# A change to a kernel

A Trainium2 kernel in raw Bass. Each change is traced through the code before it is run; then its result is given, and at the end why.

## The inputs

From the reference program:

~~~python
D_MODEL = 2048
BATCH = 1
SEQ = 256
DEPTH = 2
EXPAND = 2
D_INNER = EXPAND * D_MODEL
PLE_DIM = 256
N_MIXERS = 2
POOL_WINDOWS = (2, 4, 8, 16)
N_POOL_GROUPS = len(POOL_WINDOWS)
POOL_GROUP_DIM = D_INNER // N_POOL_GROUPS
LRU_HEADS = 16
LRU_BLOCK = D_INNER // LRU_HEADS
CONV_WIDTH = 4
LRU_C = 8.0
RMS_EPS = 1e-6
N_POOL_LAYERS = (DEPTH + 1) // 2
N_LRU_LAYERS = DEPTH // 2
MLA_HEADS = 8
MLA_NOPE = 128
MLA_ROPE = 64
MLA_QK = MLA_NOPE + MLA_ROPE
MLA_V = 128
MLA_Q_RANK = 512
MLA_KV_RANK = 512
MLA_WIDTH = MLA_HEADS * MLA_V
ROPE_THETA = 10000.0
Q_BLOCK = 128
SGU_GROUPS = 8
SGU_CHUNK = 128
SGU_WIDTH = 1024
SGU_GROUP_DIM = SGU_WIDTH // SGU_GROUPS
GLA_HEADS = 4
GLA_DK = 128
GLA_DV = 256
GLA_GATE_RANK = 16
GLA_TAU = 16.0
GLA_CHUNK = 128
GLA_WIDTH = GLA_HEADS * GLA_DV
N_BRANCH = 3
BRANCH_WIDTH = 1024
EPS = 1e-6
IN_COLS = sum(IN_SIZES)
IN_SPLITS = tuple(int(c) for c in np.cumsum(IN_SIZES)[:-1])
_drawn_inputs = setup_inputs
def setup_inputs(seed=0):
    out = dict(first_inputs(seed))
    for name, value in second_inputs(seed + 1).items():
        if name != "x":
            out[name + "_2"] = value
    return out
def setup_inputs(seed=0):
    import zlib
    import numpy as np
    out = dict(_drawn_inputs(seed))
    spreads = {}
    factors = {'conv_b': 3.203,
     'lru_ba': 8.0,
     'lru_bx': 8.0,
     'g_ple_in': 3.72,
     'norm_g_2': 8.0,
     'mla_cq_norm_2': 8.0,
     'mla_ckv_norm_2': 8.0,
     'mla_w_uq_2': 3.654,
     'mla_q_norm_2': 8.0,
     'mla_k_norm_2': 8.0,
     'sgu_v_norm_2': 8.0,
     'sgu_b_s_2': 8.0,
     'gla_w_a2_2': 5.455,
     'gla_b_a_2': 8.0,
     'gla_o_norm_2': 8.0}
    for name, (base, spread) in spreads.items():
        noise = np.random.default_rng([zlib.crc32(name.encode()), seed]).standard_normal(out[name].shape)
        drawn = base * np.exp(spread * noise) if base else spread * noise
        out[name] = __import__('jax').numpy.asarray(drawn.astype(out[name].dtype))
    for name, factor in factors.items():
        out[name] = (out[name] * factor).astype(out[name].dtype)
    return out
~~~

## The kernel

This version passes the check below. Parts that the changes do not touch are left out, as marked.

~~~python
from contextlib import ExitStack
import numpy as np
import concourse.bass as bass
from concourse import mybir
P = 128
HALF = P // 2
T = 256
D = 2048
DI = 4096
ND = D // P
NI = DI // P
PLE = 256
NP_ = PLE // P
UNIT_TILES = 8
UNIT = UNIT_TILES * P
SLOTS = 4
LOOKAHEAD = SLOTS - 1
# ... lines 18 to 20 left out
CHUNKS = ((0, 1), (1, 2), (2, 4), (4, 8), (8, 12), (12, 16))
# ... lines 22 to 26 left out
LATE_SUMS = (1, 2, 3, 4)
MIX_ORDER = (2, 1, 0)
LRU_BANKS = 6
# ... lines 30 to 36 stand in the diff
EPS = 1e-6
POOL_WINDOWS = (2, 4, 8, 16)
PAD = 16
TAPS = 4
HEADS = 16
A_HEADS, NOPE, ROPE, RANK = 8, 128, 64, 512
# ... lines 43 to 53 left out
class Product:
    def __init__(self, depth, operand):
        self.depth, self.operand = depth, operand
class Stage:
    def __init__(self, name, products, turns, readers):
        self.name, self.products, self.turns, self.readers = name, products, turns, readers
# ... lines 60 to 65 left out
        self.units = tile // UNIT_TILES
        self.width = len(products)
# ... lines 68 to 71 left out
        self.fed = name in FED
        self.by_rows = self.fed
        self.by_token = name in BY_TOKEN
    def bank(self, i, j):
        if self.fed and i < 2:
            return WIDE_BANKS[j]
# ... lines 78 to 84 stand in the diff
    def last_unit(self, i, j):
        whole = self.by_token or self.by_rows and i == 0
        return self.units - 1 if whole else self.products[j].last_unit
# ... lines 88 to 130 left out
def build(nc, weights, x_in, x_first_in, p_in, channels, inv_counts, tables, positions, w_a2, w_s, b_s, x_scratch,
          out):
    with ExitStack() as ctx:
# ... lines 134 to 138 left out
        w_hi = sb("w_hi", [P, SLOTS, UNIT], F32R)
        w_lo = sb("w_lo", [P, SLOTS, UNIT], F32R)
        sb("xs_offset", [P, 112])
        xs = sb("xs", [P, ND, 2 * T], F32R)
# ... lines 143 to 151 left out
        power = sb("power", [P, 6])
        ones_col, eps_col, eps4_col, eps128_col = (power[:, 2:3], power[:, 3:4], power[:, 1:2],
                                                   power[:, 4:5])
        chan = sb("chan", [P, N_CHANNELS])
        with ExitStack() as temps:
            taps_in = sb("taps_in", [P, 2, PAD + T], F32, temps)
            p_raw = sb("p_raw", [P, NP_, T], F32, temps)
# ... lines 159 to 168 left out
        def place(name, at, shape, dt=F32):
            with ExitStack() as over:
                if at:
                    sb(f"under_{name}", [P, int(at * 256)], F32, over)
                return sb(name, shape, dt, over)[:]
        inner, wide = place("inner", 0, [P, NI, 2 * T], F32R), place("wide", 64, [P, NI, T])
        o_buf, x_buf = wide[:, 0:ND, :], wide[:, ND:NI, :]
        gated = place("gated", 0, [P, ND, T])
        win, inv_count = place("win", 96, [P, 6, PAD + T]), place("inv_count", 103, [P, 4, PAD])
# ... lines 178 to 183 stand in the diff
        g_x, g_e = place("g_x", 16, [P, 4, T]), place("g_e", 20, [P, 4, T])
        g_d = [place("g_d0", 16, [P, 4, T]), place("g_d1", 20, [P, 4, T])]
        b_cum, g_q = place("b_cum", 24, [P, 4, T]), place("g_q", 28, [P, 4, T])
# ... lines 187 to 217 left out
        pm = ctx.enter_context(nc.psum_tensor("pm", [P, 3, 2 * T], F32))
        raw_in = [sem(f"raw_in{s}") for s in range(SLOTS)]
        hi_done, lo_done, pe_mark = sem("hi_done"), sem("lo_done"), sem("pe_mark")
        dve_read, act_read = sem("dve_read"), sem("act_read")
        act_ready, res_ready = sem("act_ready"), sem("res_ready")
# ... lines 223 to 227 left out
        p_loaded, p_hi, p_ready = sem("p_loaded"), sem("p_hi"), sem("p_ready")
        x_updated, x_hi, x_sq, xs_ready = sem("x_updated"), sem("x_hi"), sem("x_sq"), sem("xs_ready")
# ... lines 230 to 253 left out
        row_spread, row_copied = sem("row_spread"), sem("row_copied")
# ... lines 255 to 269 left out
        def stage(name, products, turns, signals, count=None, readers=None):
            s = Stage(name, products, turns, readers or "D" * len(products))
            s.layer = layer
            s.counts = {}
            s.signals, s.count = signals, count or turns * len(products)
            s.n_banks = {"lru": LRU_BANKS, "squared": ALL_BANKS, "plain": ALL_BANKS}.get(name, BANKS)
            s.by_rows = s.fed or name == "wo" or name == "squared" and layer == 1
            stages.append(s)
        for layer in range(2):
# ... lines 279 to 283 left out
            else:
                stage("conv", [Product(ND, from_xs) for _ in range(4)], NI // 4, "t q p")
                lru = []
                for h in range(4):
                    lru += [Product(2, lambda turn, k, h=h: inner[:, turn * 8 + 2 * h + k, :])
                            for _ in range(4)] + [Product(ND, from_xs) for _ in range(2)]
# ... lines 290 to 299 stand in the diff
            stage("gqk", four(), 2, "")
            stage("rope_k", [Product(ND, from_xs)], 1, "")
            stage("gv", by_token(ND, from_xs), 2, "")
# ... lines 303 to 319 left out
        unit0 = bank0 = mark0 = 0
# ... lines 321 to 354 left out
        def used_before(s, i, u):
            if u:
                return used(s, i, u - 1)
            return used(s, i - 1, s.units - 1) if i else s.mark0
        def product_end(s, i, j):
            p = s.products[j]
            if s.by_token:
                return i * len(s.marks) + (s.mark0 + len(s.marks))
            if s.fed and i < 2:
                return s.mark0 + 2 * len(s.marks)
            if s.by_rows and i == 0:
                return s.mark0 + len(s.marks)
            return i * len(s.marks) + (s.mark0 + s.marks_to(p.first_tile + p.depth))
# ... lines 368 to 370 left out
        READ = {"D": dve_read, "A": act_read}
        def read_of(s, i, j):
            e = s.readers[j]
            return READ[e], i * s.readers.count(e) + (s.read0[e] + s.readers[:j + 1].count(e))
# ... lines 375 to 381 stand in the diff
        def occupant(s, i, j):
            n, b = stages.index(s), s.bank(i, j)
            while True:
                j -= 1
                if j < 0:
                    i, j = i - 1, s.width - 1
                if i < 0:
                    n -= 1
                    if n < 0:
                        return None
                    s = stages[n]
                    i, j = s.turns - 1, s.width - 1
                if s.bank(i, j) == b:
                    return s, i, j
# ... lines 396 to 428 left out
        def _(sp):
# ... lines 430 to 443 left out
            for s in stages:
                def turn(i):
# ... lines 446 to 456 left out
        def _(pe):
            def products(s, i, ready, after, side):
                tile = 0
                for j, p in enumerate(s.products):
                    bank = product_bank(s, i, j)
                    held = occupant(s, i, j)
# ... lines 463 to 465 left out
                    while k < p.depth:
                        u, c = divmod(p.first_tile + k, UNIT_TILES)
                        n = min(p.depth - k, UNIT_TILES - c)
                        slot = (s.unit0 + u) % SLOTS
# ... lines 470 to 634 left out
            def keep_warm(count):
                for _ in range(count):
                    nc.tensor.matmul(pm[:, 0, 0:P], mean_d[:, :], mean_d[:, :], start=True, stop=True)
# ... lines 638 to 788 left out
            def attention_output(c, h):
# ... lines 790 to 794 left out
                nc.tensor.matmul(pm[:, 2, P:T], v1, probs_t[:, T:T + P], start=False, stop=True,
                                 skip_group_check=True).then_inc(att_o, 1)
            def attention(c):
# ... lines 798 to 812 left out
                for h in range(A_HEADS + 2):
                    yield 79 + 3 * h
                    if h < A_HEADS:
                        attention_scores(c, h)
                    if h >= 2:
# ... lines 818 to 823 stand in the diff
            pe.wait_ge(consts_ready, 1)
# ... lines 825 to 830 stand in the diff
                        pe.wait_ge(att_done, A_HEADS)
                    fed_turn(s, feeds, "ple" if s.name == "gate" else "enter")
# ... lines 833 to 844 left out
                elif s.name == "plain":
                    def ready(j, k):
                        if j == 0:
                            pe.wait_ge(p_ready, l * NP_ + k + 1)
# ... lines 849 to 857 left out
                if s.name in ("uq", "uk"):
                    pe.wait_ge(res_ready, ends[l, "latent"]["q"])
                for i in range(2 if s.fed else 1 if s.by_rows else 0, s.turns):
# ... lines 861 to 863 left out
                    if s.name == "pooled":
                        pe.wait_ge(tile_split, i * 8 + 8)
                    elif s.name == "lru":
# ... lines 867 to 892 stand in the diff
        @block.scalar
        def _(sc):
            def split_hi(n, slot, free):
                if n >= n_units:
                    return
                sc.wait_ge(raw_in[slot], (n - slot) * 4 + 16)
                wait(sc, pe_mark, free)
                nc.scalar.activation(w_hi[:, slot, :], raw[:, slot, :], ACT.Copy).then_inc(hi_done, 1)
            def hi_tiles(f, gain, chunk):
                k0, k1 = CHUNKS[chunk]
                if f == 0:
                    sc.wait_ge(x_first[chunk], 16)
# ... lines 905 to 911 stand in the diff
            def fetch_x(b):
                k0, k1 = CHUNKS[b]
                sc.dma_start(x_buf[:, k0:k1, :], x_in[:, k0:k1, :]).then_inc(x_first[b], 16)
            def squares(f, b):
                if f == 5 and b >= 2:
# ... lines 917 to 922 stand in the diff
            def fed_turn(s, f, gain):
                def split(u):
                    n_ = s.unit0 + u + LOOKAHEAD
                    split_hi(n_, n_ % SLOTS, used_before(s, u // s.units, u % s.units))
                if f == 0:
# ... lines 928 to 930 left out
                    for first_, (ready_, made) in enumerate(((raw_half, half_hi), (raw_in[0], hi_done))):
                        w = slice(first_ * UNIT // 2, (first_ + 1) * UNIT // 2)
                        sc.wait_ge(ready_, 16)
                        nc.scalar.activation(w_hi[:, 0, w], raw[:, 0, w], ACT.Copy).then_inc(made, 1)
# ... lines 935 to 960 left out
                    sc.wait_ge(chan_in, 16)
                elif f < 5:
# ... lines 963 to 968 stand in the diff
                    if s.name == "gate":
                        split(2)
                        hi_tiles(f, gain, 3)
# ... lines 972 to 996 left out
            def root(l, which, width=D, eps=eps_col):
                q = norms[l, which]
                sc.wait_ge(ms_ready, q + 1)
                wait(sc, rstd_ready, q)
                nc.scalar.activation(rms[:], ms_bank[:, 0:T], ACT.Sqrt, scale=D / width,
                                     bias=eps).then_inc(root_ready, 1)
            def gate_root(l):
                q = norms[l, "gate"]
# ... lines 1005 to 1012 stand in the diff
                    .then_inc(scaled, 1)
            def rope_tables():
# ... lines 1015 to 1066 left out
            def attention(c):
# ... lines 1068 to 1097 left out
                for h in range(A_HEADS + 2):
                    g = c * A_HEADS + h
                    if h >= 2:
                        yield 80 + 3 * h
                        sc.wait_ge(att_o, g - 1)
                        nc.scalar.activation(q_buf[:, h - 2, :], pm[:, 2, 0:T], ACT.Copy).then_inc(att_done, 1)
                    yield 81 + 3 * h if h else 80
                    if 1 <= h <= A_HEADS:
                        sc.wait_ge(att_turned, g)
                        nc.scalar.activation(probs_t[:], pm[:, 1, 0:3 * P], ACT.Copy).then_inc(att_pt, 1)
# ... lines 1108 to 1120 left out
            sc.wait_ge(mean_made, 1)
            nc.scalar.activation(power[:, 5:6], mean_d[:, 0:1], ACT.Copy)
            feeds = gelus = 0
# ... lines 1124 to 1129 stand in the diff
                        for m in (ND - 2, ND - 1):
                            scale_gated(feeds // 2 - 1, m)
                    fed_turn(s, feeds, f"g_pre{l}" if l < 2 and s.name != "gate" else f"g_ple_in{l}" if l < 2 else
# ... lines 1133 to 1143 left out
                if s.name == "gqk":
                    sc.wait_ge(pe_mark, s.mark0)
# ... lines 1146 to 1166 left out
                def head_root(i, h):
# ... lines 1168 to 1170 left out
                    nc.scalar.activation(m_, m_, ACT.Sqrt, scale=1.0 / 16).then_inc(lru_root, 1)
                def turn(i):
                    for u in range(s.units):
                        n_ = s.unit0 + u + LOOKAHEAD
# ... lines 1175 to 1177 left out
                        if s.name == "lru":
# ... lines 1179 to 1183 left out
                                    for j in range(2):
                                        tanh_z(*((i, h - 1) if h else (i - 1, 3)), j)
                            elif q == 2:
# ... lines 1187 to 1201 stand in the diff
                            if s.name == "squared":
                                sc.wait_ge(pe_mark, product_end(s, i_, j))
                                wait(sc, pool_done, m + (s.base["p"] - 3))
                                nc.scalar.activation(o_buf[:, m, :], product_bank(s, i_, j), ACT.Copy,
                                                     scale=col(f"g_post{l}", m))
                                nc.scalar.activation(val[:, j, :], product_bank(s, i_, j), ACT.Square)\
                                    .then_inc(act_read, 1)
# ... lines 1209 to 1211 left out
                            if s.name == "latent":
                                sc.wait_ge(*read_of(s, i_, j))
# ... lines 1214 to 1218 left out
                            if s.name == "mix_gate":
                                sc.wait_ge(pe_mark, product_end(s, i_, j))
# ... lines 1221 to 1227 left out
                                nc.scalar.activation(gate_of(j), product_bank(s, i_, j), ACT.Tanh,
                                                     scale=tok_half[:, j:j + 1]).then_inc(act_read, 1)
# ... lines 1230 to 1238 left out
                            if s.name in ("silu", "za", "zc", "zb"):
                                sc.wait_ge(*read_of(s, i_, j))
# ... lines 1241 to 1247 left out
                        if s.name == "squared" and l and i == 0 and u == 0:
                            for j in range(2):
                                tanh_z(HEADS // 4 - 1, 3, j)
# ... lines 1251 to 1266 stand in the diff
                        if s.name == "uq" and u in (2, 4):
                            gelu_tanh(1 + u // 2)
                        if s.name == "gv" and l == 2 and i == 1 and u == 4:
# ... lines 1270 to 1284 left out
                def tanh_z(i, h, j):
                    z = i * 8 + 2 * h + j
                    sc.wait_ge(*read_of(named[1, "lru"], i, 6 * h + 4 + j))
# ... lines 1288 to 1320 left out
        def _(ve):
            link = lambda ins: dve_chain.link(ve, ins)
            def split_lo(n, slot):
                if n >= n_units:
                    return
                ve.wait_ge(hi_done, n + 1)
                nc.vector.tensor_tensor(w_lo[:, slot, :], raw[:, slot, :], w_hi[:, slot, :].bitcast(F32),
                                        ALU.subtract).then_inc(lo_done, 1)
            def product(s, i, j):
                ve.wait_ge(pe_mark, product_end(s, i, j))
                return product_bank(s, i, j)
# ... lines 1332 to 1339 left out
            def update(f, chunk):
                k0, k1 = CHUNKS[chunk]
                o_ = o_buf[:, k0:k1, :]
                if f in (2, 4):
                    ve.wait_ge(scaled, (f // 2 - 1) * ND + k1)
                link(nc.vector.tensor_tensor(o_, o_, rstd_r[:, None, :].broadcast_to([P, k1 - k0, T]), ALU.mult))
                nc.vector.tensor_tensor(x_buf[:, k0:k1, :], x_buf[:, k0:k1, :], o_, ALU.add)\
                    .then_inc(x_updated, 1)
            def lead_tile(f):
                x_, t_, hi = lead[:, 0, :], lead[:, 1, :], xs[:, 0, 0:T]
                ve.wait_ge(lead_ready, f)
                ve.wait_ge(row_spread, f // 2)
                link(nc.vector.tensor_tensor(t_, t_, ms_bank[:, 0:T], ALU.mult))
                nc.vector.tensor_tensor(hi, x_, t_, ALU.add).then_inc(x_hi, 1)
                link(nc.vector.tensor_tensor(x_, x_, t_, ALU.add))
                ve.wait_ge(x_hi, f * ND + 1)
                nc.vector.tensor_tensor(xs[:, 0, T:2 * T], x_, hi.bitcast(F32), ALU.subtract).then_inc(xs_ready, 1)
            def lows(f, gain, chunk):
                for k in range(*CHUNKS[chunk]):
                    ve.wait_ge(x_hi, f * ND + k + 1)
                    nc.vector.scalar_tensor_tensor(
                        out=xs[:, k, T:2 * T], in0=x_buf[:, k, :], scalar=col(gain, k),
                        in1=xs[:, k, 0:T].bitcast(F32), op0=ALU.mult, op1=ALU.subtract)\
                        .then_inc(xs_ready, 1)
            def fed_turn(s, f, gain):
                def split(u):
                    n_ = s.unit0 + u + LOOKAHEAD
                    split_lo(n_, n_ % SLOTS)
                if f == 0:
                    ve.wait_ge(first_loaded, 16)
                    ve.wait_ge(x_hi, 1)
                    nc.vector.scalar_tensor_tensor(
                        out=xs[:, 0, T:2 * T], in0=first_in[:, 0:T], scalar=first_in[:, T:T + 1],
                        in1=xs[:, 0, 0:T].bitcast(F32), op0=ALU.mult, op1=ALU.subtract).then_inc(xs_ready, 1)
# ... lines 1374 to 1389 left out
                elif f == 5:
                    lows(f, gain, 5)
# ... lines 1392 to 1398 stand in the diff
                        update(f, 0)
                        lows(f, gain, 1)
                        update(f, 2)
                        lows(f, gain, 2)
                    if s.name == "gate":
                        update(f, 3)
# ... lines 1405 to 1411 stand in the diff
                        update(f, 3)
                        split(0)
# ... lines 1414 to 1424 left out
                for u in range(7, 2 * s.units):
                    split(u)
                    if u == (15 if f in LATE_SUMS else 14):
# ... lines 1428 to 1434 stand in the diff
                ve.wait_ge(pos_ready, 16)
                ve.wait_ge(tables_in, 16)
                ang, n_ = sq[:], acc_kv[:]
# ... lines 1438 to 1456 left out
            def gla_difference(c, n, levels):
                h, half = divmod(n, 2)
# ... lines 1459 to 1467 left out
            def gla_select(c, n):
                h, half = divmod(n, 2)
# ... lines 1470 to 1491 left out
            def gla(c):
# ... lines 1493 to 1502 left out
                x_, e_ = flat(g_x), flat(g_e)
# ... lines 1504 to 1572 left out
            def softmax_start(c, h):
                g, s_, slot = c * A_HEADS + h, att_s[h % 2], h % 2
# ... lines 1575 to 1592 left out
            def softmax_end(c, h):
                g, p_, slot = c * A_HEADS + h, probs[h % 2], h % 2
# ... lines 1595 to 1687 left out
            def window_split(m):
# ... lines 1689 to 1693 left out
                nc.vector.tensor_tensor(inner[:, m, T:2 * T], a, inner[:, m, 0:T].bitcast(F32),
                                        ALU.subtract).then_inc(tile_split, 1)
            feeds = gelus = 0
            side = None
            half_done = []
# ... lines 1699 to 1704 stand in the diff
                    if s.name != "gate" and 0 < feeds < 5:
                        gate_norm(feeds // 2 - 1)
# ... lines 1707 to 1712 left out
                def first(i, j):
                    m = i * s.width + j
                    if s.name == "conv" and m >= 2:
# ... lines 1716 to 1722 stand in the diff
                        nc.vector.tensor_tensor(win[:, j % 4, PAD:], product(s, i, j), rstd_x[:],
                                                ALU.mult).then_inc(dve_read, 1)
                    elif s.name == "pooled":
                        nc.vector.tensor_scalar(wide[:, m, :], product(s, i, j), col("pool_b", m),
                                                col("pool_scale", m), ALU.add, ALU.mult)\
                            .then_inc(dve_read, 1)
                    elif s.name in ("silu", "gate", "za", "zc", "zb", "ub", "latent"):
# ... lines 1730 to 1732 left out
                        nc.vector.tensor_tensor(v, product(s, i, j), rstd_x[:], ALU.mult)\
                            .then_inc(dve_read, 1)
                    elif s.name == "mix_gate":
                        return
                    elif s.name == "mix_branch":
                        ve.wait_ge(*read_of(stages[n - 1], 0, j))
                        if s.branch == 0:
                            wait(ve, mix_turned, mix_block(s))
                        nc.vector.scalar_tensor_tensor(
                            out=gate_of(j) if s.branch else sums_of(j), in0=gate_of(j), scalar=1.0,
                            in1=product(s, i, j), op0=ALU.add, op1=ALU.mult).then_inc(dve_read, 1)
# ... lines 1744 to 1769 left out
                    elif s.name == "conv":
                        x_ = taps_in[:, j % 2, :]
                        nc.vector.tensor_tensor(x_[:, PAD:], product(s, i, j), rstd_x[:], ALU.mult)\
                            .then_inc(dve_read, 1)
                def second(i, j):
# ... lines 1775 to 1781 left out
                    elif s.name == "conv":
                        x_, o_ = taps_in[:, j % 2, :], wide[:, m, :]
# ... lines 1784 to 1791 left out
                        ins.then_inc(res_ready, 1)
                    elif s.name == "latent":
                        ve.wait_ge(act_ready, m + (s.base["t"] + 1))
                        nc.vector.scalar_tensor_tensor(
# ... lines 1796 to 1798 left out
                            .then_inc(res_ready, 1)
                    elif s.name in ("silu", "za", "zc", "zb"):
# ... lines 1801 to 1808 left out
                        nc.vector.scalar_tensor_tensor(out=a, in0=a, scalar=0.5, in1=y[:, m, :],
                                                       op0=ALU.mult, op1=ALU.mult).then_inc(res_ready, 1)
# ... lines 1811 to 1818 stand in the diff
                        ve.wait_ge(merged_hi, 2 * block_ + half + 1)
                        nc.vector.tensor_tensor(merged[:, m:m + 2, T:2 * T],
# ... lines 1821 to 1823 left out
                def gate_last():
                    for m, dest, made in ((ND - 2, val[:, 1, :], sq_ahead), (ND - 1, val[:, 0, :], sq_last)):
# ... lines 1826 to 1828 left out
                        ve.wait_ge(res_ready, m + (s.base["q"] + 1))
                        nc.vector.tensor_tensor(dest, gated[:, m, :], gated[:, m, :], ALU.mult).then_inc(made, 1)
# ... lines 1831 to 1882 left out
                def finish_z(i, h, j):
# ... lines 1884 to 1888 left out
                    nc.vector.tensor_tensor(a, a, wide[:, z, :], ALU.mult).then_inc(res_ready, 1)
                def lru_unit(i, u):
# ... lines 1891 to 1905 left out
                    elif q == 4:
                        read_z(i, h, 1)
# ... lines 1908 to 1916 stand in the diff
                            gate_last()
                        if s.name == "uq":
# ... lines 1919 to 1948 left out
                            window_split(window_rest.pop(0))
                        if s.name == "squared" and l and i == 0 and u == 0:
                            scan(HEADS // 4 - 1, 3)
# ... lines 1952 to 1964 stand in the diff
                            update(feeds, 1)
                            lows(feeds, f"g_ple_in{l}", 0)
# ... lines 1967 to 1993 left out
        def _(gp):
# ... lines 1995 to 1999 left out
            def gla(c):
                for n in range(2 * G_HEADS):
# ... lines 2002 to 2008 left out
                    h, half = divmod(n, 2)
# ... lines 2010 to 2049 left out
            for n, s in enumerate(stages):
# ... lines 2051 to 2065 left out
                def post(i, j, group=None):
# ... lines 2067 to 2070 left out
                    if s.name == "window":
                        x_ = win[:, j % 4, :]
# ... lines 2073 to 2107 left out
                def turn(i):
# ... lines 2109 to 2129 left out
                def split_z(t):
                    for j in range(2):
                        z = 2 * t + j
                        wait(gp, pool_done, z + named[1, "lru"].base["p"])
                        gp.wait_ge(res_ready, z + (named[1, "lru"].base["q"] + 1))
                        split(inner[:, z, :], act[:, j, :])
                def gelu_inner(m):
# ... lines 2137 to 2139 left out
                    gp.wait_ge(*read_of(s, *divmod(m, s.width)))
                    wait(gp, res_ready, m + (s.base["q"] - (1 if s.by_token else 3)))
# ... lines 2142 to 2144 left out
                if s.name == "window":
                    gp.wait_ge(counts_in, 16)
                    for group in range(4):
                        def group_turn(i):
                            for j in range(4):
# ... lines 2150 to 2156 stand in the diff
                    side.run(at_unit(s, s.turns - 1, s.units - 1))
                if s.name == "mix_gate" and side is not None:
                    side.run(at_unit(s, 0, s.units - 1))
# ... lines 2160 to 2175 left out
def tiles(w):
    k, n = w.shape
    return w.reshape(k // P, P, n // P, P).transpose(2, 0, 1, 3)
# ... lines 2179 to 2182 left out
def constant_tables():
# ... lines 2184 to 2186 left out
    for level in range(LEVELS - 1):
        half = i >> level
# ... lines 2189 to 2206 left out
def kernel(**inputs):
# ... lines 2208 to 2210 left out
    parts = []
    def first_by_rows(w, n=8):
        return [w[:n].transpose(1, 0, 2, 3), w[n:]]
# ... lines 2214 to 2216 left out
    for l in range(2):
# ... lines 2218 to 2222 left out
        else:
            for h in range(HEADS):
# ... lines 2225 to 2231 stand in the diff
    part = {n: slice(starts[i], starts[i + 1]) for i, n in enumerate(names)}
    for l in range(2):
# ... lines 2234 to 2236 left out
        parts += [tiles(kr_ar), by_token(tiles(w[:, part["gv"]]))] + [tiles(w[:, part[n]]) for n in ("cq", "ckv")]
        parts.append(by_token(tiles(w[:, part["vb"]])))
        w_q = a["mla_w_uq_2"][l].reshape(RANK, A_HEADS, QK)
        half = ROPE // 2
# ... lines 2241 to 2247 left out
        gates = [by_token(g) for g in tiles(w[:, part["gate"]]).reshape(3, ND, ND, P, P)]
# ... lines 2249 to 2304 left out
~~~

## The check

Each version is built for the chip and then run in the instruction-level simulator with its race detector on. The run must end, and the outputs must be finite and agree with the reference within bounds. A version can fail by a data race, a semaphore race, a deadlock, NaN or inf, wrong values, a read of memory that it has not written, or a refusal by the build. The simulator fills memory that was never written with NaN and refuses most reads of bytes that still belong to an earlier tile. The race detector takes semaphore waits and drains, with what follows from them, as order. Queue order serves between TensorE's matmuls and transposes, except in the row-tile case below; on another engine it does not order a compute instruction's write after an earlier compute instruction's read, whatever the distance. It also counts as data races, when nothing orders them, two engines on one PSUM bank and 32-partition quadrant, reads included; two matmuls from different row tiles of one tiling mode into one bank and quadrant; and two Pool instructions in which different Q7 cores both read or both write the same 16 partitions, the cores being counted from each operand's start partition. A wait on an engine's compute instruction covers its earlier compute instructions. Most reads of SBUF or PSUM bytes last written under another tensor's name are refused, padding included.

## Change 1, to the kernel above

~~~diff
--- before.py
+++ after.py
@@ -30,7 +30,9 @@
 ALL_BANKS = 7
 WIDE_BANKS = (2, 3, 5, 6)
 NEXT_BANKS = (0, 1, 4, 2, 3, 5, 6)
-PLAIN_BANKS = (0, 4, 2, 3, 1, 5, 6)
+PLAIN_BANKS = ((0, 4, 2, 3, 1, 5, 6, 0, 4, 2, 3, 1, 5, 6, 0, 4), (0, 4, 2, 3, 1, 5, 6, 0, 2, 3, 4, 1))
+AHEAD = 4
+AHEAD_BANKS = (1, 1, 4, 4)
 WO_BANKS = (1, 2, 6, 4, 3, 0, 5, 1, 2, 6, 3, 5, 2, 4, 0, 1)
 MIX_BLOCKS = 4
 PACED = 208
@@ -78,7 +80,9 @@
         if self.fed:
             return NEXT_BANKS[((i - 2) * self.width + j) % ALL_BANKS]
         if self.name == "plain":
-            return PLAIN_BANKS[j % ALL_BANKS]
+            return PLAIN_BANKS[self.layer][j]
+        if self.name == "ahead":
+            return AHEAD_BANKS[j]
         if self.name == "wo":
             return WO_BANKS[i * self.width + j]
         return (self.bank0 + i * self.width + j) % self.n_banks
@@ -178,6 +182,8 @@
         lru_act = [place("lru_act0", 96, [P, 4, T]), place("lru_act1", 100, [P, 4, T])]
         y_abc, merged = place("y_abc", 0, [P, 24, 2 * T], F32R), place("merged", 48, [P, ND, 2 * T], F32R)
         sq_sum = place("sq_sum", 40, [P, 4, T])
+        p_split, plain_ahead = place("p_split", 104, [P, NP_, 2 * T], F32R), place("plain_ahead", 108, [P, AHEAD, T])
+        p_raw_ahead = place("p_raw_ahead", 112, [P, NP_, T])
         latent = place("latent", 32, [P, 8, 2 * T], F32R)
         pos_int = place("pos_int", 96, [P, T], mybir.dt.int32)
         gqk, g_v = place("gqk", 0, [P, 8, T]), place("g_v", 8, [P, 2, 1024])
@@ -290,10 +296,17 @@
                 stage("lru", lru, HEADS // 4, "t q p", count=NI,
                       readers="AAAADD" * 4)
             stage("squared", [Product(NI, from_inner) for _ in range(4)], ND // 4, "p", readers="AAAA")
-            stage("plain", [Product(NP_, lambda turn, k: xs[:, ND - NP_ + k, :]) for _ in range(16)], 1, "",
-                  readers="AAAD" * 4)
+            if layer == 0:
+                stage("plain", [Product(NP_, lambda turn, k: xs[:, ND - NP_ + k, :]) for _ in range(ND)], 1, "",
+                      readers="AAAD" * 4)
+            else:
+                stage("plain", [Product(NP_, lambda turn, k: p_split[:, k, :]) for _ in range(ND - AHEAD)], 1, "",
+                      readers="AAAD" * 3)
             stage("gate", [Product(ND, from_xs) for _ in range(4)], ND // 4, "t q p")
             stages[-1].counts = {"t": ND, "q": ND, "p": ND - 2}
+            if layer == 0:
+                stage("ahead", [Product(NP_, lambda turn, k: p_split[:, k, :]) for _ in range(AHEAD)], 1, "",
+                      readers="AAAA")
         for layer in (2, 3):
             by_token = lambda depth, x: [Product(4 * depth // 2, x) for _ in range(2)]
             four = lambda: [Product(ND, from_xs) for _ in range(4)]
@@ -375,7 +388,8 @@
         def read_end(s):
             return read_of(s, s.turns - 1, s.width - 1)
         def product_bank(s, i, j):
-            b, half = s.bank(i, j), slice(T, 2 * T) if s.fed and i == 1 else slice(0, T)
+            second = s.fed and i == 1 or s.name == "ahead" and j % 2
+            b, half = s.bank(i, j), slice(T, 2 * T) if second else slice(0, T)
             if s.by_token:
                 half = slice(0, 2 * T)
             return banks[:, b, half] if b < BANKS else pm[:, b - BANKS, half]
@@ -818,6 +832,29 @@
                         attention_output(c, h - 2)
                     if 1 <= h <= A_HEADS:
                         attention_turn(c, h - 1)
+            def ahead_product(s, j):
+                slot, bank = s.unit0 % SLOTS, product_bank(s, 0, j)
+                if j % 2 == 0:
+                    held = occupant(s, 0, j)
+                    if held is not None:
+                        pe.wait_ge(*read_of(*held))
+                if j == 0:
+                    pe.wait_ge(hi_done, s.unit0 + 1)
+                for k in range(NP_):
+                    if j == 0:
+                        pe.wait_ge(p_ready, NP_ + k + 1)
+                    w, x = slice((j * NP_ + k) * P, (j * NP_ + k + 1) * P), s.products[j].operand(0, k)
+                    nc.tensor.matmul(bank, w_hi[:, slot, w], x[:, 0:T], start=(k == 0 and j % 2 == 0), stop=False,
+                                     skip_group_check=True)
+                    nc.tensor.matmul(bank, w_hi[:, slot, w], x[:, T:2 * T], start=False, stop=False,
+                                     skip_group_check=True)
+                if j == 0:
+                    pe.wait_ge(lo_done, s.unit0 + 1)
+                for k in range(NP_):
+                    w, x = slice((j * NP_ + k) * P, (j * NP_ + k + 1) * P), s.products[j].operand(0, k)
+                    ins = nc.tensor.matmul(bank, w_lo[:, slot, w], x[:, 0:T], start=False, stop=(k == NP_ - 1),
+                                           skip_group_check=True)
+                ins.then_inc(pe_mark, 1)
             side = None
             pe.wait_ge(mean_made, 1)
             keep_warm(11)
@@ -825,6 +862,8 @@
             feeds = 0
             for n, s in enumerate(stages):
                 l = s.layer
+                if s.name == "ahead":
+                    continue
                 ready = after = None
                 if s.fed:
                     if l == 3:
@@ -867,26 +906,38 @@
                         pe.wait_ge(pool_done, stages[n - 1].base["p"] + i * 8 + 8)
                     products(s, i, None if i else ready, after, side)
                 if s.name == "gate":
-                    pe.wait_ge(*read_of(s, 3, 0))
-                    keep_warm(4)
+                    filled = l == 0
+                    if filled:
+                        ahead_product(named[0, "ahead"], 0)
+                    else:
+                        pe.wait_ge(*read_of(s, 3, 0))
+                        keep_warm(4)
                     pe.wait_ge(root_ready, norms[l, "gate"])
                     for j, (a, made, at) in enumerate(((acc[:, :], pool_done, s.end["p"]),
                                                        (val[:, 1, :], sq_ahead, l + 1),
                                                        (val[:, 0, :], sq_last, l + 1))):
+                        if filled and j == 2:
+                            ahead_product(named[0, "ahead"], 1)
                         pe.wait_ge(made, at)
                         for tb in range(2):
                             ins = nc.tensor.matmul(ms_bank[:, T + tb:T + tb + 1], a[:, tb * P:(tb + 1) * P],
                                                    mean_d[:, 0:1], start=(j == 0 and tb == 0),
                                                    stop=(j == 2 and tb == 1), skip_group_check=True)
                     ins.then_inc(ms_ready, 1)
-                    keep_warm(3)
+                    if filled:
+                        ahead_product(named[0, "ahead"], 2)
+                    else:
+                        keep_warm(3)
                     pe.wait_ge(rstd_ready, norms[l, "gate"] + 1)
                     for tb in range(2):
                         ins = nc.tensor.matmul(ms_bank[:, tb * P:(tb + 1) * P],
                                                rms[:, 4 + tb:5 + tb].broadcast_to([P, P]), col("ident", 0, P),
                                                start=True, stop=True, skip_group_check=True)
                     ins.then_inc(row_spread, 1)
-                    keep_warm(5)
+                    if filled:
+                        ahead_product(named[0, "ahead"], 3)
+                    else:
+                        keep_warm(5)
                 if s.name == "mix_branch" and s.block == MIX_BLOCKS - 1 and s.branch == 2:
                     assert side.finished()
                     side = None
@@ -905,7 +956,8 @@
                 elif f == 5:
                     sc.wait_ge(*read_of(named[2, "wo"], k0 // 4, 3))
                 else:
-                    sc.wait_ge(x_updated, (f - 1) * len(CHUNKS) + (chunk if f in (2, 4) and chunk == 1 else chunk + 1))
+                    before_0 = f in (2, 4) and chunk == 1 or f == 2 and chunk == 2
+                    sc.wait_ge(x_updated, (f - 1) * len(CHUNKS) + (chunk if before_0 else chunk + 1))
                 for k in range(k0, k1):
                     nc.scalar.activation(xs[:, k, 0:T], x_buf[:, k, :], ACT.Copy, scale=col(gain, k))\
                         .then_inc(x_hi, 1)
@@ -917,6 +969,8 @@
                     sc.wait_ge(sq_used, 5 * 2 + b - 1)
                 if f < 5 and b == 3:
                     sc.wait_ge(sq_used, f * 2 + 1)
+                if f == 2 and b == 0:
+                    sc.wait_ge(x_updated, (f - 1) * len(CHUNKS) + 3)
                 dest = sq_sum if f < 5 and b == 0 else act if b % 2 else val
                 nc.scalar.activation(dest[:, :, :], x_buf[:, 4 * b:4 * b + 4, :], ACT.Square)\
                     .then_inc(x_sq, 1)
@@ -963,6 +1017,8 @@
                     if s.name != "gate":
                         hi_tiles(f, gain, 1)
                         hi_tiles(f, gain, 2)
+                    if f == 2:
+                        read_ahead(AHEAD - 1)
                     split(0)
                     squares(f, 0)
                     split(1)
@@ -1005,8 +1061,17 @@
                 sc.wait_ge(ms_ready, q + 1)
                 wait(sc, rstd_ready, q)
                 nc.scalar.activation(rms[:, 0:2], ms_bank[:, T:T + 2], ACT.Sqrt, bias=eps4_col).then_inc(root_ready, 1)
+                if l == 0:
+                    ahead = named[0, "ahead"]
+                    split_hi(ahead.unit0 + LOOKAHEAD, (ahead.unit0 + LOOKAHEAD) % SLOTS, used_before(ahead, 0, 0))
+                    for j in range(AHEAD - 1):
+                        read_ahead(j)
                 sc.wait_ge(x_hi, 2 * (l + 1) * ND + 1)
                 nc.scalar.activation(rstd_r[:], ms_bank[:, 0:T], ACT.Copy).then_inc(row_copied, 1)
+            def read_ahead(j):
+                ahead = named[0, "ahead"]
+                sc.wait_ge(pe_mark, product_end(ahead, 0, j))
+                nc.scalar.activation(plain_ahead[:, j, :], product_bank(ahead, 0, j), ACT.Copy).then_inc(act_read, 1)
             def scale_gated(l, m):
                 sc.wait_ge(res_ready, m + (named[l, "gate"].base["q"] + 1))
                 nc.scalar.activation(o_buf[:, m, :], gated[:, m, :], ACT.Copy, scale=col(f"g_ple_out{l}", m))\
@@ -1124,6 +1189,8 @@
             side = None
             for n, s in enumerate(stages):
                 l = s.layer
+                if s.name == "ahead":
+                    continue
                 if s.fed:
                     if s.name != "gate" and 0 < feeds < 5:
                         gate_root(feeds // 2 - 1)
@@ -1187,15 +1254,19 @@
                                 head_decay(i, h)
                             elif q == 3:
                                 head_root(i, h)
+                        if s.name == "plain" and l and u == 0:
+                            nc.scalar.activation(power[:, 5:6], eps_col, ACT.Sqrt)
+                            root(l, "out")
                         for i_, j in events(s, i, u):
                             m = i_ * s.width + j
                             if s.name == "plain":
                                 if s.readers[j] == "D":
                                     continue
+                                m += ND - s.width
                                 sc.wait_ge(pe_mark, product_end(s, i_, j))
                                 nc.scalar.activation(gated[:, m, :], product_bank(s, i_, j), ACT.Copy)\
                                     .then_inc(act_read, 1)
-                                if j == 13:
+                                if j == s.width - 3:
                                     hi_tiles(feeds, f"g_ple_in{l}", 1)
                                     split_hi(n_, n_ % SLOTS, used_before(s, i, u))
                                 continue
@@ -1251,16 +1322,19 @@
                         if s.name == "squared" and i == 0 and u == 6:
                             sc.wait_ge(res_ready, s.base["q"])
                             sc.dma_start(x_buf, x_scratch if l else x_in).then_inc(x_loaded, 16)
-                            sc.dma_start(p_raw[:], p_in[l]).then_inc(p_loaded, 16)
-                        if s.name == "squared" and i == 1 and u == 3:
-                            sc.wait_ge(p_loaded, 16 * (l + 1))
+                            if l == 0:
+                                sc.dma_start(p_raw[:], p_in[0]).then_inc(p_loaded, 16)
+                                sc.dma_start(p_raw_ahead, p_in[1]).then_inc(p_loaded, 16)
+                        if s.name == "squared" and l == 0 and i == 1 and u == 3:
+                            sc.wait_ge(p_loaded, 32)
                             sc.wait_ge(pe_mark, s.mark0)
                             nc.scalar.activation(xs[:, ND - NP_:ND, 0:T], p_raw[:], ACT.Copy).then_inc(p_hi, 1)
-                        if s.name == "plain" and u == 1:
+                            nc.scalar.activation(p_split[:, :, 0:T], p_raw_ahead, ACT.Copy).then_inc(p_hi, 1)
+                        if s.name == "plain" and l == 0 and u == 1:
                             root(l, "out")
-                        if s.name == "plain" and u == 2:
+                        if s.name == "plain" and u == s.units - 2:
                             hi_tiles(feeds, f"g_ple_in{l}", 0)
-                        if s.name == "plain" and u == 3:
+                        if s.name == "plain" and u == s.units - 1:
                             hi_tiles(feeds, f"g_ple_in{l}", 2)
                         if s.name == "vb" and i == 1 and u in (1, 2):
                             gelu_tanh(u - 1)
@@ -1392,7 +1466,17 @@
                     for u in range(7):
                         split(u)
                 else:
-                    if s.name != "gate":
+                    if f == 2:
+                        lead_tile(f)
+                        ve.wait_ge(row_copied, f // 2)
+                        update(f, 1)
+                        update(f, 2)
+                        lows(f, gain, 1)
+                        lows(f, gain, 2)
+                        n_ = named[0, "ahead"].unit0 + LOOKAHEAD
+                        split_lo(n_, n_ % SLOTS)
+                        update(f, 0)
+                    elif s.name != "gate":
                         lead_tile(f)
                         ve.wait_ge(row_copied, f // 2)
                         update(f, 1)
@@ -1405,7 +1489,7 @@
                         split(0)
                         lows(f, gain, 3)
                         split(1)
-                        for j in (11, 15):
+                        for j in (7, 11) if s.layer else (11, 15):
                             read_plain(j)
                         split(2)
                     else:
@@ -1428,7 +1512,7 @@
                         norm(s.layer, "ple" if s.name == "gate" else "enter", rstd_x)
             def read_plain(j):
                 plain = named[s.layer, "plain"]
-                nc.vector.tensor_copy(gated[:, j, :], product(plain, 0, j)).then_inc(dve_read, 1)
+                nc.vector.tensor_copy(gated[:, j + ND - plain.width, :], product(plain, 0, j)).then_inc(dve_read, 1)
             def flat(a):
                 return a.rearrange("p a b -> p (a b)")
             def rope_angles():
@@ -1699,6 +1783,8 @@
             decay_steps = lru_decay()
             for n, s in enumerate(stages):
                 l = s.layer
+                if s.name == "ahead":
+                    continue
                 if n and s.name not in ("pooled", "lru", "squared", "uq", "uk", "uv", "mix_gate", "mix_branch", "wo"):
                     wait(ve, pool_done, s.base["p"])
                 if s.fed:
@@ -1716,7 +1802,7 @@
                         ve.wait_ge(res_ready, m + (s.base["q"] - 1))
                     v = val[:, j % 4, :]
                     if s.name == "plain":
-                        if s.readers[j] == "D" and j < 11:
+                        if s.readers[j] == "D" and j < (7 if l else 11):
                             read_plain(j)
                     elif s.name == "window":
                         wait(ve, pool_done, m + (s.base["p"] - 3))
@@ -1811,8 +1897,9 @@
                     elif s.name == "gate":
                         ve.wait_ge(act_ready, m + (s.base["t"] + 1))
                         g_ = gated[:, m, :]
-                        nc.vector.scalar_tensor_tensor(out=g_, in0=a, scalar=1.0, in1=g_, op0=ALU.add, op1=ALU.mult)\
-                            .then_inc(res_ready, 1)
+                        plain_ = plain_ahead[:, m, :] if l and m < AHEAD else g_
+                        nc.vector.scalar_tensor_tensor(out=g_, in0=a, scalar=1.0, in1=plain_, op0=ALU.add,
+                                                       op1=ALU.mult).then_inc(res_ready, 1)
                 def low_of_sums(block_):
                     for half in range(2):
                         m = block_ % MIX_BLOCKS * 4 + 2 * half
@@ -1908,9 +1995,9 @@
                 def turn(i):
                     for u in range(s.units):
                         n_ = s.unit0 + u + LOOKAHEAD
-                        if s.name == "plain" and u == 2:
+                        if s.name == "plain" and u == s.units - 2:
                             update(feeds, 2)
-                        if s.name == "plain" and u == 3:
+                        if s.name == "plain" and u == s.units - 1:
                             lows(feeds, f"g_ple_in{l}", 2)
                         gate_end = s.name == "gate" and i == 3 and u == s.units - 1
                         if gate_end:
@@ -1952,13 +2039,14 @@
                         if s.name == "squared" and l and i == 0 and u == 1:
                             finish_z(HEADS // 4 - 1, 3, 0)
                             finish_z(HEADS // 4 - 1, 3, 1)
-                        if s.name == "squared" and i == 1 and u == 3:
-                            ve.wait_ge(p_hi, l + 1)
-                            for k in range(NP_):
-                                x_ = xs[:, ND - NP_ + k, :]
-                                nc.vector.tensor_tensor(x_[:, T:2 * T], p_raw[:, k, :], x_[:, 0:T].bitcast(F32),
-                                                        ALU.subtract).then_inc(p_ready, 1)
-                        if s.name == "plain" and u == 1:
+                        if s.name == "squared" and l == 0 and i == 1 and u == 3:
+                            for made, (x_, p_) in enumerate(((xs[:, ND - NP_:ND, :], p_raw), (p_split, p_raw_ahead))):
+                                ve.wait_ge(p_hi, made + 1)
+                                for k in range(NP_):
+                                    nc.vector.tensor_tensor(x_[:, k, T:2 * T], p_[:, k, :],
+                                                            x_[:, k, 0:T].bitcast(F32),
+                                                            ALU.subtract).then_inc(p_ready, 1)
+                        if s.name == "plain" and u == (0 if l else 1):
                             ve.wait_ge(x_loaded, 16 * (l + 1))
                             norm(l, "out", rstd_r)
                             update(feeds, 0)
@@ -2150,7 +2238,7 @@
                                 post(i, j, group)
                         for i in (2 * group, 2 * group + 1):
                             group_turn(i)
-                elif s.name not in ("pooled", "plain", "rope_k", "gqk", "gv", "uq", "uk", "uv", "mix_gate", "mix_branch", "wo"):
+                elif s.name not in ("pooled", "plain", "ahead", "rope_k", "gqk", "gv", "uq", "uk", "uv", "mix_gate", "mix_branch", "wo"):
                     for i in range(s.turns):
                         turn(i)
                 if s.name in ("uq", "uk", "uv"):
@@ -2225,7 +2313,9 @@
                 parts += [tiles(a["lru_wa"][0, h]), tiles(a["lru_wx"][0, h]), w_z[2 * h:2 * h + 2]]
         w_out = tiles(a["w_out"][l])
         parts += first_by_rows(w_out, 4) if l else [w_out]
-        parts += [tiles(a["w_ple"][l])] + first_by_rows(tiles(a["w_ple_gate"][l]))
+        parts += [tiles(a["w_ple"][l])[AHEAD if l else 0:]] + first_by_rows(tiles(a["w_ple_gate"][l]))
+        if l == 0:
+            parts.append(tiles(a["w_ple"][1])[:AHEAD])
     sizes = (RANK, RANK, ROPE, 1024, 1024, 1024, 1024, 512, 512, 1024, 16, 1024, 3 * D)
     starts = np.cumsum((0,) + sizes)
     names = ("cq", "ckv", "kr", "za", "ub", "vb", "zb", "gq", "gk", "gv", "ar", "zc", "gate")
~~~

### Trace

**1. Hunks in order.**
- `PLAIN_BANKS` becomes per layer. `AHEAD = 4` and `AHEAD_BANKS = (1, 1, 4, 4)` are new, and `bank` returns them.
- `p_split` (104), `plain_ahead` (108) and `p_raw_ahead` (112) are placed in SBUF.
- Layer 1 `plain` shrinks to 12 products on `p_split`. Stage `ahead` (4 products, readers `AAAA`) follows layer 0's `gate`.
- `product_bank` gives odd `ahead` products columns T..2T.
- PE gets `ahead_product`, called in place of `keep_warm` at the end of layer 0's gate.
- ACT: new `x_updated` counts for f == 2, `read_ahead`, extra work in `gate_root`, an early `root(1, "out")`, both p loads in layer 0.
- DVE: f == 2 update order 1, 2, 0; shifted `read_plain`; `plain_ahead` as a gate operand; both low halves of p in layer 0.
- Pool skips `ahead`. The host moves eight tiles of `w_ple[1]` behind layer 0's gate weights.

**2. Placement.** Offsets count 256 fp32, which is 1 KiB per partition. `p_split` is 2 x 512 x 4 = 4 KiB, 104..108. `plain_ahead` is 4 x 256 x 4 = 4 KiB, 108..112. `p_raw_ahead` is 2 KiB, 112..114. `wide` ends at 96, `win` at about 102.4, `inv_count` at 103.25, `lru_act1` at 104. No printed overlay meets 104..114 between layer 0's squared stage and layer 1's gate. Other placements are left out, so this says only what the printed lines show.

**3. First writes of the p buffers.** Do the new names get written before they are read? Two DMAs raise `p_loaded` to 32 and ACT waits for 32, so both have landed. ACT writes the high half of `p_split` and raises `p_hi` to 2. DVE waits for `made + 1` = 2, writes the low halves, and raises `p_ready` to 3 and 4. PE waits for `NP_ + k + 1` = 3, 4. The operands are SBUF float32r tiles, as `xs` was. Those waits cover both halves.

**4. Weights.** Eight tiles (4 products x 2) fill one unit. PE at j == 0 waits for `hi_done` and `lo_done` at `s.unit0 + 1`, later products use the same slot, and the slices that start at `(j * NP_ + k) * P` cover columns 0 to 1023. The unit three further on is split by `gate_root` on ACT after `used_before(ahead, 0, 0)` = `mark0`, and by the added `split_lo` on DVE. The host order `[:AHEAD]` after the gate, then `[AHEAD:]` for layer 1's plain, matches the stage order.

**5. Accumulation flags.** Product 0 starts with `start=True` in bank 1, clearing the bank's bits. Product 1 has no start and writes columns T..2T, whose bits are clear, so its first matmul overwrites and the rest add. The clear does not touch data. Products 2 and 3 do the same in bank 4. No start falls between the paired products within the bank in the printed gate block. The Trainium skill's PSUM page allows this idiom for disjoint columns, so the values come out right.

**6. Bank hand-over into `ahead`.** For gate i = 2, `NEXT_BANKS` gives 0, 1, 4, 2; for i = 3 it gives 3, 5, 6, 0. So bank 1 was last held by gate (2, 1) and bank 4 by (2, 2). `occupant` finds these and PE waits for their reads at j = 0 and j = 2. For odd j the wait is skipped by `if j % 2 == 0:`. Does anything else keep PE off a bank that ACT is reading at odd j? That takes one pair at a time.

**7. Pair in bank 1.** PE order is: product 0; wait `root_ready`; the matmuls of `acc` and `sq_ahead`; product 1; the `sq_last` matmuls, the last with `ms_ready`. ACT's `gate_root` begins with `sc.wait_ge(ms_ready, q + 1)`, and `read_ahead(0)` comes later in ACT's program. The wait on that matmul covers product 1, which precedes it on PE. Thus both reads of bank 1 follow both writes.

**8. Pair in bank 4.** PE after `ms_ready`: `ahead_product(.., 2)` writes bank 4, columns 0..T; then `pe.wait_ge(rstd_ready, norms[l, "gate"] + 1)`; two matmuls into `ms_bank`; `row_spread`; then `ahead_product(.., 3)` writes bank 4, columns T..2T.

ACT after the square root raises `root_ready`: `split_hi`, then `for j in range(AHEAD - 1): read_ahead(j)`, so j = 0, 1, 2. `read_ahead(2)` waits for `pe_mark` at `product_end(ahead, 0, 2)`. `marks_to` is left out, but each product raises `pe_mark` once and the first ends at tile 2, the third at tile 6, so the count fits `mark0 + 3`. The Copy then reads bank 4, columns 0..T, on all 128 partitions.

Is product 3 held until that read is over? Its j is odd, so the `occupant` wait is skipped; the `hi_done`, `p_ready` and `lo_done` waits are under `j == 0`. The only earlier wait is `rstd_ready`, raised on the DVE side from `root_ready`, which ACT raises before `split_hi` and all three reads. `row_copied` comes after the reads on ACT, but PE does not wait for it here.

The other direction: does `read_ahead(2)` wait for product 3? It waits for the third mark only; the `x_hi` wait stands after it. So the ACT read and the PE write in bank 4, all four quadrants, have no order.

**9. Does the column split save it?** No. The PSUM page says that a TensorE write and a ScalarE read in one bank and quadrant collide even on disjoint columns, and that the guard must be by bank and quadrant. The check counts the same thing as a data race. Timing makes the overlap likely too: ACT must do a 1024-column split and two reads before the third read, while DVE's short norm lets PE go on to product 3.

**10. `read_ahead(3)`.** It stands in ACT's f == 2 turn before `split(0)` and waits for the fourth mark, so it is ordered after its own product. The next owner of bank 4 goes through `occupant`, which returns (ahead, 0, 3). Whether the left-out part of PE's `fed_turn` warms `pm[:, 0]` is not shown.

**11. Update counts, f == 2.** DVE raises `x_updated` for chunks 1, 2, 0. ACT waits for base + 1 for chunk 1, base + 2 for chunk 2, and base + 3 for squares of block 0. Chunk 3 waits for base + 4. The counts agree. No cycle appears: `read_ahead(2)` needs PE's product 2, which depends only on work already done.

**12. Layer 1 plain.** Readers `AAAD` x 3: DVE reads j = 3 inside the stage (`j < 7`) and 7, 11 in the gate's turn, storing at 7, 11, 15. ACT stores j + 4. Gate m = 0..3 reads `plain_ahead`, filled by `read_ahead` long before. All 16 are covered.

**13. Weighing.** Values, counts and weight order hold. The fault is in bank 4: ACT's `read_ahead(2)` against PE's `ahead_product(.., 3)`, unordered on every schedule as far as waits go. A data race in PSUM is the forecast; the remaining doubt is the unseen `marks_to`.

Verdict before the run: it fails with a data race (chance of passing: 12 in 100).

### Result

The version failed with a data race.

~~~text
PsumBankConflict: PSUM bank conflict (core 0): Activation READ(pm) and the earlier PE WRITE(pm) both use PSUM bank 5, partitions 0-31, and nothing orders them: the earlier instruction is PE instruction #6300 and engine Activation is only synchronized with PE instructions through #6292.
Prior Instruction I-9399 :  PE Matmult out=[dt.float32@pm_set+256:[[1536, 128], [1, 256]]] in=[dt.float32r@p_split_set+512:[[1024, 128], [1, 256]], dt.float32r@w_lo_set+896:[[4096, 128], [1, 128]]] start_tensor_calc=False stop_tensor_calc=True tile_size=(128, 128) tile_position=(0, 0)  update:S[pe_mark]++1
Current Instruction I-30585 : ACT Activation wait:S[pe_mark]>=275 out=[dt.float32@plain_ahead_set+512:[[1024, 128], [1, 256]]] in=[dt.float32@pm_set:[[1536, 128], [1, 256]], 0, 1, 0] func=ActivationFunctionType.Copy  update:S[act_read]++1
~~~

## Trying a fix

Step 8 found this fault. The `plain_ahead` Copy waiting for `pe_mark` 275 is `read_ahead(2)`; PE #6300, writing `pm` from column 256, is product 3, while Activation knows PE only through #6292. PE must wait for that read before product 3. The same wait at product 1 would deadlock: `read_ahead(0)` follows `ms_ready`, which PE raises later.

~~~diff
--- before.py
+++ after.py
@@ -835,4 +835,6 @@
             def ahead_product(s, j):
                 slot, bank = s.unit0 % SLOTS, product_bank(s, 0, j)
+                if j == AHEAD - 1:
+                    pe.wait_ge(*read_of(s, 0, j - 1))
                 if j % 2 == 0:
                     held = occupant(s, 0, j)
~~~

The third ACT read of `ahead` now completes before PE touches its bank again, and `read_ahead(3)` already waits for product 3. No cycle arises: before `read_ahead(2)` ACT needs earlier marks, `ms_ready`, a loaded unit and product 2, none of which needs the new wait, and `row_spread` is raised before the new wait. The remaining risk is a fault in unseen lines, such as a `keep_warm` in bank 4 before `read_ahead(3)`, or the early `root(1, "out")`. A pass is more likely than not. Chance of passing: 72 in 100.

The patched version passed the check.

The run confirms that the wait closes the race and that no later fault shows; it was not made on a chip. The wait cures the fault. What it gives up is the overlap of product 3 with ACT's work: product 3 now stands behind ACT's split and three reads, while product 2 and the two matmuls into `ms_bank` may still run beside them. "PE must wait for that read before product 3" is too strong: `read_ahead(2)` could wait for product 3's mark instead, on ACT's side. The forecast's `keep_warm` doubt was a guess at left-out lines.

## Why change 1 failed

The rule is the check's, and the Trainium skill's PSUM page has it too: a PE write and a ScalarE read of one bank and quadrant need an order, even on disjoint columns. Before the change `keep_warm(5)` stood in product 3's place, and ACT had no read of that bank there.

A chip would be harmed where the two overlap: the page reports `PSUM_COLLISION`, with colliding readers mostly getting wrong data.

The trace in hindsight. The forecast was right, and by the right cause. Step 8 decided it and holds, with step 9's refusal of the column split. The message also bears out step 8's `mark0 + 3` count: #6292 stands eight before #6300, product 3's last matmul, and product 3's six matmuls with the two into `ms_bank` make eight, so ACT's wait reaches the last matmul of product 2 and no further.

Step 8 rested on the left-out `marks_to` and on DVE's unseen norm; step 10 left `fed_turn` open, step 2 other overlays. The patched version clears these as far as the check reaches. Step 9's likely overlap in time was not measured.

To carry over. When a change packs two matmul products into the column halves of one PSUM bank, check that waits put each engine's read of the first half either after the second product or before it; disjoint columns give no order.
